# A change to a kernel

A Trainium2 kernel in raw Bass. Each change is traced through the code before it is run; then its result is given, and at the end why.

## The inputs

From the reference program:

~~~python
D_MODEL = 1024
BATCH = 1
SEQ = 256
DEPTH = 2
N_A_LAYERS = DEPTH // 2
N_B_LAYERS = DEPTH - N_A_LAYERS
POOL_WINDOWS = (2, 4, 8, 16)
N_POOL_GROUPS = len(POOL_WINDOWS)
POOL_GROUP = D_MODEL // N_POOL_GROUPS
HEAD_DIM = 128
N_HEADS = D_MODEL // HEAD_DIM
MOBA_BLOCK = 256
MOBA_TOPK = 3
Q_CHUNK = 64
D_FF = ((8 * D_MODEL // 3 + 255) // 256) * 256
ROPE_THETA = 10000.0
EPS = 1e-6
N_SUBLAYERS = 3
N_MOD = 3 * N_SUBLAYERS
MACARON_WEIGHT = 0.5
DEPTH_2 = 1
CHUNK = 64
Q_BLOCK = 128
SSM_WIDTH = 1024
SSM_GROUP = 16
SSM_GROUPS = SSM_WIDTH // SSM_GROUP
SSM_STATE = 64
DT_MIN = 1e-3
DT_MAX = 1e-1
MLA_HEADS = 16
QK_NOPE = 64
QK_ROPE = 32
V_HEAD = 64
Q_LORA = 256
KV_LORA = 256
MLA_WIDTH = MLA_HEADS * V_HEAD
ROPE_BASE = 10000.0
IN_SPLITS = (SSM_WIDTH, SSM_WIDTH, Q_LORA, KV_LORA, QK_ROPE, MLA_WIDTH, D_MODEL, D_MODEL)
IN_WIDTH = sum(IN_SPLITS)
_drawn_inputs = setup_inputs
def setup_inputs(seed=0):
    out = dict(first_inputs(seed))
    for name, value in second_inputs(seed + 1).items():
        if name != "x":
            out[name + "_2"] = value
    return out
def setup_inputs(seed=0):
    import zlib
    import numpy as np
    out = dict(_drawn_inputs(seed))
    spreads = {}
    factors = {'kv_norm': 5.585,
     'k_norm': 8.0,
     'q_norm': 8.0,
     'b_ada_2': 5.838,
     'g_pre_2': 8.0,
     'ssm_log_dt_2': 31.88,
     'ssm_a_re_2': 64.0,
     'ssm_a_im_2': 24.328,
     'ssm_b_re_2': 36.48,
     'ssm_b_im_2': 36.208,
     'ssm_c_re_2': 35.024,
     'ssm_c_im_2': 37.456,
     'b_glu_2': 64.0,
     'g_q_norm_2': 8.0,
     'g_kv_norm_2': 8.0,
     'g_post_2': 64.0}
    for name, (base, spread) in spreads.items():
        noise = np.random.default_rng([zlib.crc32(name.encode()), seed]).standard_normal(out[name].shape)
        drawn = base * np.exp(spread * noise) if base else spread * noise
        out[name] = __import__('jax').numpy.asarray(drawn.astype(out[name].dtype))
    for name, factor in factors.items():
        out[name] = (out[name] * factor).astype(out[name].dtype)
    return out
~~~

## The kernel

This version passes the check below. Parts that the changes do not touch are left out, as marked.

~~~python
from contextlib import ExitStack
import numpy as np
import concourse.bass as bass
from concourse import mybir
F32 = mybir.dt.float32
F32R = mybir.dt.float32r
I32 = mybir.dt.int32
ALU = mybir.AluOpType
ACT = mybir.ActivationFunctionType
AX = mybir.AxisListType.X
P = 128
D = 1024
KT = D // P
T = 256
# ... lines 15 to 31 left out
G_PRE, G_POOL = 4, 15
G_FIRST = [1, 1, 1, 0]
SEGMENTS = [[(1, "silu"), (3, "silu"), (1, "silu")]] * 2 + [[(1, "silu")] * 5] + [
    [(1, "silu"), (1, "c2"), (1, "c2"), (1, "c2"), (1, None)]]
G_FFN = [4, 16, 27, 38]
M_LAYER = [0, 88]
# ... lines 38 to 67 left out
for _name, _n in [("logdt", 32), ("lr", 32), ("li", 32), ("bias", N_MOD), ("norm_g", 48),
# ... lines 69 to 72 left out
CON, NC_ = {}, 0
for _name, _n in [("eps", 1), ("ident", 128), ("ones", 128), ("rot1", 128), ("cos1", T), ("sin1", T),
# ... lines 75 to 95 left out
def head_unit(f, n):
    return (UNIT["head2"] if f == 2 else FFN_BASE[f]) + n
def g_unit(f, j):
    return (head_unit(f, 0) if j < 2 else FFN_BASE[f]) + (2 * j if j < 2 else 3 * j - (2 if f in LATE else 1))
def u_unit(f, j):
    return (head_unit(f, 0) if j < 2 else FFN_BASE[f]) + (2 * j + 1 if j < 2 else 3 * j)
# ... lines 102 to 107 left out
def build_program(nc, stream, gstream, c_rows_d, k_tab_d, vecs_d, cons_d, mask2_d, band_d, xin, pos_d, ssm_bw, ssm_bn, ssm_c, out):
    with ExitStack() as ctx:
        def sb(name, shape, dt=F32):
            return ctx.enter_context(nc.sbuf_tensor(name, shape, dt))
        def sem(name):
            return ctx.enter_context(nc.semaphore(name))
# ... lines 114 to 128 left out
        cons = sb("cons", [P, NC_])
# ... lines 130 to 133 left out
        coef = sb("coef", [P, 9, 32])
        mods = sb("mods", [P, N_MOD])
        eps_root = sb("eps_root", [P, 1])[:]
# ... lines 137 to 144 left out
            kw = {names[i]: shape[i] for i in range(1, len(shape))}
            return v.rearrange(f"p ({' '.join(names)}) -> p {' '.join(names)}", **kw) if kw else v
        def region(kb, shape):
            return region_at(kb * 256, shape)
# ... lines 149 to 154 stand in the diff
        rx_late = rh[:, 0:T]
        a_rows = rh[0:32, T:T + 2 * P]
        kT = region(40, [HEADS_1, T])
        v1 = region(48, [2, D])
        t_buf = region(56, [KT, T])
        qT = region(64, [HEADS_1, T])
        band = region(44, [4, BAND + P])
        pool_z = region(64, [2, D])
        rope_t = region(60, [2, 2, T])
        k_raw, k_turned, k_cross = region(64, [2, D]), region(82, [D]), region(86, [D])
# ... lines 165 to 172 left out
        v2 = region(40, [2, D])
# ... lines 174 to 189 left out
        rot_t = [[rope_tab[:, a:a + 2].rearrange("p a t -> p (a t)") for a in (0, 2)],
                 [cons[:, CON["cos1"] + a:CON["cos1"] + a + 2 * T] for a in (0, 2 * T)]]
# ... lines 192 to 201 left out
        quad = ctx.enter_context(nc.psum_tensor("quad", [P, 4, 512], F32))
        tiles, nrm, av_bank = quad[:, 0:2], quad[:, 2], quad[:, 3]
        yT = [acc4[:, n // 2, (n % 2) * T:(n % 2 + 1) * T] for n in range(KT)]
        y_out = [nrm, av_bank]
# ... lines 206 to 215 left out
        landed = [sem(f"landed{i}") for i in range(LAND)]
        hi_done = sem("hi_done")
        lo_done = sem("lo_done")
        used = sem("used")
# ... lines 220 to 225 stand in the diff
        one_in, den_done = sem("one_in"), sem("den_done")
        c_in, mask_in, out_st = sem("c_in"), sem("mask_in"), sem("out_st")
        a_turned, a_copied, a_stored, a_in = sem("a_turned"), sem("a_copied"), sem("a_stored"), sem("a_in")
# ... lines 229 to 236 left out
        sq_done, nrm_done, rt_done = sem("sq_done"), sem("nrm_done"), sem("rt_done")
        t_done, xh_done, xl_done = sem("t_done"), sem("xh_done"), sem("xl_done")
# ... lines 239 to 242 left out
        csilu_done, ang_done, sin_done = sem("csilu_done"), sem("ang_done"), sem("sin_done")
# ... lines 244 to 257 left out
        base_done, coef_done = sem("base_done"), sem("coef_done")
# ... lines 259 to 270 left out
            eng.wait_ge(freed[who], n)
        def vec(name, a=0, n=1):
            return vecs[:, VEC[name] + a:VEC[name] + a + n]
        def con(name, n):
# ... lines 275 to 281 stand in the diff
        def wait_bank(eng, o):
            if o >= 2:
                who, n = freed_count(o - 2)
                eng.wait_ge(freed[who], n)
        def load_unit(sp, u, slot, i=0):
# ... lines 287 to 289 left out
        def split_hi(act, u, i=0):
            act.wait_ge(landed[u % LAND], i * (16 * 12 // LAND) + 16 * (u // LAND + 1))
            if u >= RING:
                act.wait_ge(used, i * 12 + (u - RING + 1))
            nc.scalar.copy(w_hi[:, u % RING], land[:, u % LAND]).then_inc(hi_done, 1)
        def split_lo(dve, u, i=0):
            dve.wait_ge(hi_done, i * 12 + (u + 1))
            nc.vector.tensor_tensor(w_lo[:, u % RING], land[:, u % LAND], w_hi[:, u % RING].bitcast(F32),
                                    ALU.subtract).then_inc(lo_done, 1)
# ... lines 299 to 310 left out
        def _(sp):
            def g_load(b, q, i=0):
                if b >= 2:
                    sp.wait_ge(g_done, i * 8 + 4 * (b - 2) + q + 1)
                sp.dma_start(g_land[:, b % 2, q], gstream[i * 2 + b][:, q]).then_inc(g_quarter[b % 2][q], 16)
            def g_load_block(b):
                for q in range(4):
                    g_load(b, q)
            def units(name, n):
# ... lines 320 to 333 stand in the diff
            sp.dma_start(cons[:, n_first:], cons_d[:, n_first:]).then_inc(con_in, 16)
            sp.dma_start(pos_i[64:P].bitcast(I32), pos_d).then_inc(pos_in, 16)
            sp.dma_start(band, band_d).then_inc(band_in, 16)
            for f in range(4):
# ... lines 338 to 342 left out
                if f == 3:
                    sp.wait_ge(ah_done, HEADS_1)
                    sp.dma_start(c_rows["c2"], c_rows_d[1:2].to_broadcast([P, D])).then_inc(c2_row_in, 16)
# ... lines 346 to 352 left out
                    for g in range(8):
                        sp.dma_start(a_rep[16 * g:16 * g + 16].rearrange("p f r n -> p f (r n)"),
                                     powers[g // 2, g % 2].unsqueeze(0).to_broadcast(
                                         [16, KT, P])).then_inc(a_in, 16)
                u = base + 5
                for part, (reps, vector) in enumerate(SEGMENTS[f]):
                    beside = b - 1 if G_FIRST[f] and part == 0 else None
                    for q in range(2 if beside is not None else 0):
                        g_load(beside, q)
                    with sp.Fori(0, reps) as i:
                        for m in range(4):
                            for s in range(3):
                                if vector and s < 2:
                                    if beside is not None and m >= 2:
                                        sp.wait_ge(g_done, 4 * beside + 2 * (2 * (m % 2) + s) + 1)
                                    g_load(b + m // 2, 2 * (m % 2) + s, i)
                                if beside is not None and (m, s) in ((0, 2), (1, 1)):
                                    g_load(beside, m + 2)
# ... lines 371 to 373 left out
                if f == 3:
                    sp.wait_ge(g_done, 4 * N_G)
                    sp.dma_start(bn, ssm_bn).then_inc(bn_in, 16)
                if f == 0:
                    for q in range(2):
                        g_load(G_POOL, q)
                load_unit(sp, u, u % LAND)
                if f == 0:
                    units("pool", 2)
                    for q in range(2, 4):
                        g_load(G_POOL, q)
# ... lines 385 to 397 left out
            sp.dma_start(con("mask", 3 * P), mask2_d).then_inc(mask_in, 16)
# ... lines 399 to 462 left out
        def _(pe):
            def sum_squares(n):
                if n:
                    pe.wait_ge(rt_done, n)
                for k in range(KT):
                    pe.wait_ge(sq_done, KT * n + k + 1)
                    m = nc.tensor.matmul(nrm[:, 0:T], ones, t_buf[:, k], start=(k == 0), stop=(k == KT - 1))
                m.then_inc(nrm_done, 1)
# ... lines 471 to 558 left out
            def pair_sums(e):
                for k in range(0, KT, 2):
                    pe.wait_ge(sq_pair, 4 * e + k // 2 + 1)
                    m = nc.tensor.matmul(late_sum, ones, t_buf[:, k], start=(k == 0), stop=(k == KT - 2))
                m.then_inc(nrm_done, 1)
# ... lines 564 to 568 left out
            def late_head(f, stage, beside=lambda: None):
# ... lines 570 to 573 left out
                first_units(head_unit(f, 0), [quad[:, b, 0:T + 2] for b in range(3)], *late_in[f], KT * stage,
                            between=lambda: (pair_sums(e), beside()))
                late_unit(f, 3, head_unit(f, 3), 0)
# ... lines 577 to 594 left out
            def ffn(f, stage, hi=x_hi, lo=x_lo):
# ... lines 596 to 599 left out
                first_units(base, [tiles[:, 0, 0:T], tiles[:, 0, T:2 * T], tiles[:, 1, 0:T]], hi, lo, KT * stage,
# ... lines 601 to 615 left out
            def attention(n0, groups, tile, qq, kk, vv, parts, vdim, ws, ready, beside, between):
                def scores(g):
# ... lines 618 to 620 left out
                    for h in range(2):
                        for qt, cols in SEEN:
                            m = nc.tensor.matmul(acc4[:, h, cols], qq[0:parts, 2 * g + h, qt * P:(qt + 1) * P],
                                                 kk[0:parts, 2 * g + h, 0:(qt + 1) * P], start=True, stop=True)
# ... lines 625 to 629 left out
                for g in range(groups):
# ... lines 631 to 645 left out
                    for h in range(2):
                        head = 2 * g + h
                        if vdim == P:
                            dst = tiles[:, tile(g) % 2, h * T:(h + 1) * T]
                        else:
                            dst = tiles[h * vdim:(h + 1) * vdim, tile(g) % 2, 0:T]
                        nc.tensor.matmul(dst, vv[:, 0, head * vdim:(head + 1) * vdim], pt[:, h, 0:T],
                                         start=True, stop=False)
                        m = nc.tensor.matmul(dst[:, P:T], vv[:, 1, head * vdim:(head + 1) * vdim], pt[:, h, T:T + P],
                                             start=False, stop=True)
# ... lines 656 to 661 stand in the diff
            keep_busy(5, cons[:, CON["ident"]:CON["ident"] + T])
            ffn(0, 0)
            pe.wait_ge(con_in, 16)
            sum_squares(1)
# ... lines 666 to 679 left out
            for n in range(KT):
# ... lines 681 to 683 left out
                nc.tensor.matmul(tiles[:, o % 2, 0:BAND], pool_z[:, 0, n * P:(n + 1) * P], band[:, g, 0:BAND],
                                 start=True, stop=False, skip_group_check=True)
                m = nc.tensor.matmul(tiles[:, o % 2, P:T], pool_z[:, 1, n * P:(n + 1) * P], band[:, g, BAND:],
# ... lines 687 to 710 left out
            for c, bank in enumerate((tiles[:, 0], tiles[:, 1], av_bank, acc4[:, 3])):
# ... lines 712 to 722 left out
            def q_rot(h):
                pe.wait_ge(q_out, h + 1)
                pe.wait_ge(q_sqd, h + 1)
                nc.tensor.matmul(qacc[h], con("rot1", P), qT[:, h], start=True, stop=True).then_inc(q_rotd, 1)
            def q_sum(half):
                pe.wait_ge(q_sqd, 4 * half + 4)
                for h in range(4):
                    for qt in range(2):
                        c = 3 * P + 8 * half + 2 * h + qt
                        m = nc.tensor.matmul(nrm[:, c:c + 1], q_sq[:, h, qt * P:(qt + 1) * P], ones[:, 0:1], start=True,
                                             stop=True)
                m.then_inc(q_sums, 1)
            def scores1(h):
# ... lines 736 to 740 left out
                nc.tensor.matmul(tiles[:, h % 2, 0:P], qT[:, h, 0:P], kT[:, h, 0:P], start=True, stop=True)
                nc.tensor.matmul(tiles[:, h % 2, P:3 * P], qT[:, h, P:T], kT[:, h], start=True,
                                 stop=True).then_inc(sc1_done, 1)
            def turn1(h):
# ... lines 745 to 747 left out
                for c in range(3):
                    m = nc.tensor.transpose(nrm[:, c * P:(c + 1) * P], sm1[:, h % 4, c * P:(c + 1) * P], ident)
# ... lines 750 to 845 left out
            def kvup_unit(n):
# ... lines 847 to 860 left out
                for tt in range(2):
                    m = products(pe, tiles[:, o % 2, tt * T:(tt + 1) * T],
# ... lines 863 to 927 left out
            pe.wait_ge(rt_done, 7)
            pe.wait_ge(sq_sum, KT - 2)
            nc.tensor.matmul(nrm[:, 0:T], ones, t_buf[:, 0], start=True, stop=False)
            pe.wait_ge(sq_done, KT * 8)
            nc.tensor.matmul(nrm[:, 0:T], ones, t_buf[:, KT - 1], start=False, stop=True).then_inc(nrm_done, 1)
        @block.scalar
        def _(act):
# ... lines 935 to 939 left out
            def split(name, a, b):
                for n in range(a, b):
                    split_hi(act, UNIT[name] + n)
            def squares(n, ready, last_unit=None, beside=None):
                nc.scalar.activation(eps_root, con("eps", 1), ACT.Sqrt)
                for k in range(KT):
                    ready(k)
                    nc.scalar.square(t_buf[:, k], x[:, k]).then_inc(sq_done, 1)
                    if beside is not None and k < KT - 1:
                        split_hi(act, beside + k)
                act.wait_ge(nrm_done, n + 1)
                nc.scalar.activation(rx, nrm[:, 0:T], ACT.Sqrt, bias=con("eps", 1), scale=1.0 / D).then_inc(rt_done, 1)
                if last_unit is not None:
                    split_hi(act, last_unit)
                if beside is not None:
                    split_hi(act, beside + KT - 1)
            def norm_hi(stage):
                for k in range(KT):
                    norm_hi_tile(stage, k, t_buf, x_hi)
            def norm_hi_tile(stage, k, t, hi):
                act.wait_ge(t_done, rows_before(stage) + k + 1)
                nc.scalar.activation(hi[:, k], t[:, k], ACT.Identity,
                                     bias=coef[:, stage, 8 + k:9 + k]).then_inc(xh_done, 1)
            def late_rows(f, stage, n, ready, before=None, after=None):
                nc.scalar.activation(eps_root, con("eps", 1), ACT.Sqrt)
                for k in range(KT):
                    ready(k)
                    nc.scalar.activation(late_in[f][0][:, k, 0:T], x[:, k], ACT.Identity,
                                         scale=coef[:, stage, k:k + 1]).then_inc(xh_done, 1)
# ... lines 969 to 979 stand in the diff
                    nc.scalar.activation(eps_root, con("eps", 1), ACT.Silu)
            def late_shifts(f, j, i, per, a=0, n=2):
                act.wait_ge(used, i * 3 * per + ((u_unit(f, j) if a + n > 1 else g_unit(f, j)) + 1))
                b = 2 * (j % 2) + a
                nc.scalar.copy(shift_s[:, j % 2, a:a + n], quad[:, b:b + n, T]).then_inc(shifts_out, 1)
            def late_silu(f, j, i, per):
                act.wait_ge(shifts_out, i * per + ((FFN_TILES + 1) * LATE.index(f) + j + 1))
                act.wait_ge(scaled_done, i * per + (FFN_TILES * LATE.index(f) + j + 1))
                nc.scalar.activation(gate_up[:, j % 2, 0], gate_up[:, j % 2, 0], ACT.Silu,
                                     bias=shift_s[:, j % 2, 0:1]).then_inc(silu_done, 1)
            def late_hi(f, j, i, per):
                nd = OWNER[:TILE[f"ffn{f}"]].count("d")
                act.wait_ge(freed["d"], i * per + (nd + j + 1))
                act.wait_ge(used, i * 3 * per + (FFN_BASE[f] + 3 * j) if j or per else head_unit(f, 0))
                nc.scalar.copy(h_hi[:, j % 2], gate_up[:, j % 2, 1]).then_inc(late_hh, 1)
            def ffn_late(f):
                base = FFN_BASE[f]
                j0 = 2
                for part, (reps, _) in enumerate(SEGMENTS[f]):
                    with act.Fori(0, reps) as i:
                        for m in range(4):
# ... lines 1001 to 1005 left out
                            split_hi(act, o_unit(f, j - 2), i)
                            late_silu(f, j - 2, i, 4)
                            split_hi(act, u_unit(f, j), i)
                            late_hi(f, j - 2, i, 4)
                            split_hi(act, u_unit(f, j) + 1, i)
# ... lines 1011 to 1017 left out
                split_hi(act, base + 65)
                late_silu(f, FFN_TILES - 1, 0, 0)
                split_hi(act, base + 66)
                late_shifts(f, FFN_TILES - 1, 0, 0, 1, 1)
                late_hi(f, FFN_TILES - 1, 0, 0)
            def silu_step(f, j, u, i, per):
# ... lines 1024 to 1028 left out
                nc.scalar.activation(silu_b[:, j % 2], tiles[:, j % 2, 0:T], ACT.Silu).then_inc(silu_done, 1)
            def key_steps(part, m):
# ... lines 1031 to 1036 left out
                elif (part, m) == (1, 0):
                    nc.scalar.activation(q_r[:, 0], q_r[:, 0], ACT.Sqrt, bias=con("eps", 1),
                                         scale=1.0 / HEAD_DIM).then_inc(k_rooted, 1)
                elif part == 1 and m >= 2 or part == 2 and m < 2:
                    act.wait_ge(k_factor, 1)
                    n = 4 * (part - 1) + m - 2
                    for c, tt, head in cols[4 * n:4 * n + 4]:
                        nc.scalar.activation(k_raw[:, tt, head], k_raw[:, tt, head], ACT.Identity,
                                             scale=q_r[:, 0, c:c + 1]).then_inc(k_scaled, 1)
# ... lines 1046 to 1048 left out
            def ffn(f, pre):
                base = FFN_BASE[f]
                for s in range(pre, 4):
                    split_hi(act, base + s)
                split_hi(act, base + 4)
                silu_step(f, 0, u_unit(f, 0), 0, 0)
                j0 = 2
                for part, (reps, _) in enumerate(SEGMENTS[f]):
                    with act.Fori(0, reps) as i:
                        for m in range(4):
                            u = g_unit(f, j0 + m)
                            for s in range(3):
                                split_hi(act, u + s, i)
# ... lines 1062 to 1065 left out
                split_hi(act, o_unit(f, 21))
# ... lines 1067 to 1070 left out
            def tile_of(name, n):
                return tiles[:, (TILE[name] + n) % 2, 0:T]
            def exps(n, g, ws, scale):
                sm, pt = ws[g % 2]
                act.wait_ge(mx_done, n + 1)
                for h in range(2):
                    for qt, cols in SEEN:
                        r = 2 * qt + h
                        nc.scalar.activation(sm[:, h, cols], sm[:, h, cols], ACT.Exp, bias=att_s[:, g % 2, 4 + r:5 + r],
                                             scale=scale, accum_out=att_s[:, g % 2, 8 + r:9 + r]).then_inc(ex_done, 1)
            def probs_t(n, g, ws, tile):
                sm, pt = ws[g % 2]
                act.wait_ge(pt_done, n + 1)
# ... lines 1084 to 1101 stand in the diff
            split("pool", 0, 2)
            split_hi(act, UNIT["ffn1"])
            squares(1, lambda k: act.wait_ge(x_upd, k + 1))
            norm_hi(1)
            split_hi(act, UNIT["ffn1"] + 1)
# ... lines 1107 to 1110 left out
            for tt in range(2):
                nc.scalar.copy(pool_z[:, tt, 512:D], acc4[:, 2 * tt + 1]).then_inc(pz_done, 1)
            split_hi(act, UNIT["ffn1"] + 2)
# ... lines 1114 to 1121 left out
            norm_hi(4)
            split_hi(act, UNIT["kv"] + 3)
            for h in range(16):
# ... lines 1125 to 1129 left out
                split_hi(act, UNIT["kv"] + h + 4)
# ... lines 1131 to 1143 left out
            squares(4, lambda k: act.wait_ge(x_upd, 2 * KT + k + 1), UNIT["q"] + 3)
            norm_hi(5)
            for c, bank in enumerate((tiles[:, 0], tiles[:, 1], av_bank, acc4[:, 3])):
                keys_out(c, bank)
            def q_evacuate(h):
                act.wait_ge(used, UNIT["q"] + h + 1)
                nc.scalar.activation(qT[:, h], qacc[h], ACT.Identity, scale=vec("q_norm")).then_inc(q_out, 1)
                if h == 4:
                    act.wait_ge(q_sums, 1)
                nc.scalar.square(q_sq[:, h % 4], qacc[h]).then_inc(q_sqd, 1)
            def q_root(half):
                act.wait_ge(q_sums, half + 1)
                c = 3 * P + 8 * half
                nc.scalar.activation(q_r[:, 0, 8 * half:8 * half + 8], nrm[:, c:c + 8], ACT.Sqrt, bias=con("eps", 1),
                                     scale=1.0 / HEAD_DIM).then_inc(q_roots, 1)
            def exp_head(h):
                act.wait_ge(shift1, h + 1)
                for qt, cols in ((0, slice(0, P)), (1, slice(P, 3 * P))):
                    nc.scalar.activation(sm1[:, h % 4, cols], sm1[:, h % 4, cols], ACT.Exp,
                                         bias=att1_s[:, 1, h % 2, qt:qt + 1], scale=q_r[:, 1, 2 * h + qt:2 * h + qt + 1],
                                         accum_out=att1_s[:, 2, h % 2, qt:qt + 1]).then_inc(exp1, 1)
            def probs_head(h):
# ... lines 1166 to 1168 left out
                nc.scalar.copy(pt1[:, h % 2], nrm[:, 0:3 * P]).then_inc(probc1, 1)
# ... lines 1170 to 1172 left out
            for h in range(3):
                q_evacuate(h)
                split_hi(act, UNIT["q"] + h + 4)
# ... lines 1176 to 1180 left out
            split_hi(act, UNIT["q"] + 7)
            exp_head(1)
            for h in range(2):
                q_evacuate(5 + h)
                split_hi(act, UNIT["q"] + 8 + h)
# ... lines 1186 to 1189 left out
            split_hi(act, UNIT["q"] + 10)
            out_hi(2)
            q_root(1)
            split_hi(act, UNIT["q"] + 11)
            for h in range(3, HEADS_1):
# ... lines 1195 to 1198 left out
                if h < 7:
                    split_hi(act, UNIT["o"] + h + 1)
# ... lines 1201 to 1204 left out
            squares(6, lambda k: act.wait_ge(x_upd, 4 * KT + k + 1), UNIT["lat"] + 3)
            norm_hi(7)
# ... lines 1207 to 1209 left out
            def ahead(n=1):
                for _ in range(n):
                    if next_unit[0] < N_UNITS:
                        split_hi(act, next_unit[0])
                        next_unit[0] += 1
            for n in range(4):
# ... lines 1216 to 1218 left out
                nc.scalar.square(lat_sq[:, n], lat_raw[:, n]).then_inc(lsq_done, 1)
# ... lines 1220 to 1227 left out
            for n in range(6):
                u_evacuate("u", n, n)
                if n == 1:
                    act.wait_ge(lsum_done, 1)
                    nc.scalar.activation(rh[:], nrm[:], ACT.Sqrt, bias=con("eps", 1),
                                         scale=1.0 / 256).then_inc(lrt_done, 1)
# ... lines 1234 to 1273 left out
            nc.scalar.activation(zm, zm, ACT.Silu).then_inc(zm_done, 1)
            def mla_hi(n):
                act.wait_ge(af_done, 4 + n + 1)
                nc.scalar.copy(a_hi[:, n], t_buf[:, n]).then_inc(ah_done, 1)
# ... lines 1278 to 1284 left out
            for i, (nm, n) in enumerate(GATES):
                o = TILE[nm] + n
                if nm == "zs":
                    evacuate(o, tile_of(nm, n), zs_t[:, n], ACT.Silu)
# ... lines 1289 to 1305 left out
            for n in range(KT):
                if n >= 2:
                    act.wait_ge(gv_done, n - 1)
                evacuate(TILE["glu"] + 2 * n, tile_of("glu", 2 * n), sig_t[:, n % 2], ACT.Sigmoid,
                         bias=vec("b_glu", 8 + n))
# ... lines 1311 to 1318 left out
            nc.scalar.activation(eps_root, con("eps", 1), ACT.Sqrt)
# ... lines 1320 to 1323 left out
            for n in range(KT):
                wait_tile(act, TILE["out"] + n)
                nc.scalar.square(t_buf[:, n], tile_of("out", n)).then_inc(sq_done, 1)
                evacuate(TILE["out"] + n, tile_of("out", n), o_raw[:, n], ACT.Identity, scale=coef[:, 8, n:n + 1])
                ahead()
            act.wait_ge(nrm_done, 8)
            nc.scalar.activation(rx, nrm[:, 0:T], ACT.Sqrt, bias=con("eps", 1), scale=1.0 / D).then_inc(rt_done, 1)
        @block.vector
        def _(dve):
            chain = [0]
            blocks = [G_PRE]
# ... lines 1335 to 1339 left out
            def g_part(b, q, vector, i=0):
                rows = g_land[:, b % 2, q]
                dve.wait_ge(g_quarter[b % 2][q], i * 16 + 16 * (b // 2 + 1))
                V.scalar_tensor_tensor(out=rows, in0=rows, scalar=1.0, in1=c_rows[vector], op0=ALU.mult, op1=ALU.mult,
                                       accum_out=mods[:, bass.ds(i * 8 + (4 * b + q), 1)]).then_inc(g_done, 1)
            def g_block(b):
                for q in range(4):
                    g_part(b, q, "silu")
            def hidden(f, j, i, per):
# ... lines 1349 to 1351 left out
                V.tensor_tensor(hid[:, j % 2], silu_b[:, j % 2], tiles[:, j % 2, T:2 * T],
# ... lines 1353 to 1360 left out
            def late_scale(f, j, i, per):
                dve.wait_ge(shifts_out, i * per + ((FFN_TILES + 1) * LATE.index(f) + j + 1))
                b = 2 * (j % 2)
                V.tensor_tensor(gate_up[:, j % 2], quad[:, b:b + 2, 0:T], rx_late.unsqueeze(1).to_broadcast([P, 2, T]),
# ... lines 1365 to 1381 left out
            def late_shift(stage, e):
                sh = coef[:, stage, 8:16].unsqueeze(2).to_broadcast([P, KT, 2])
                hi, lo = late_in[LATE[e]]
                V.tensor_copy(hi[:, :, T:T + 2], sh).then_inc(shift_cols, 1)
                dve.wait_ge(shift_cols, 2 * e + 1)
                V.tensor_tensor(lo[:, :, T:T + 2], sh, hi[:, :, T:T + 2].bitcast(F32),
                                ALU.subtract).then_inc(shift_cols, 1)
            def late_rows(f, stage, n):
# ... lines 1390 to 1392 left out
                    V.scalar_tensor_tensor(out=lo[:, k, 0:T], in0=x[:, k], scalar=coef[:, stage, k:k + 1],
                                           in1=hi[:, k, 0:T].bitcast(F32), op0=ALU.mult,
                                           op1=ALU.subtract).then_inc(xl_done, 1)
                for k in range(0, KT, 2):
# ... lines 1397 to 1405 stand in the diff
                if isinstance(weight, float):
                    link(V.tensor_scalar(coef[:, stage, 16:24], coef[:, stage, 24:32], 1.0, weight, ALU.add, ALU.mult))
# ... lines 1408 to 1422 stand in the diff
            def norm_t(stage):
                for k in range(KT):
                    norm_tile(stage, k, t_buf)
                for k in range(KT):
                    norm_lo(stage, k, t_buf, x_hi, x_lo)
            def norm_tile(stage, k, t, factor=rx):
                V.scalar_tensor_tensor(out=t[:, k], in0=x[:, k], scalar=coef[:, stage, k:k + 1], in1=factor,
                                       op0=ALU.mult, op1=ALU.mult).then_inc(t_done, 1)
# ... lines 1431 to 1439 left out
            def power_part(n):
                k, part = divmod(n, 4)
                w, new = (wt[:, k - 1] if k else bw), wt[:, k]
                if part == 0:
# ... lines 1444 to 1446 left out
                    V.tensor_tensor(w_m[0], w, a_rep[:, :, 0].unsqueeze(2).to_broadcast([P, KT, 2, 64]), ALU.mult)
                elif part == 1:
                    link(V.tensor_tensor(w_m[1], w, a_rep[:, :, 1].unsqueeze(2).to_broadcast([P, KT, 2, 64]), ALU.mult))
# ... lines 1450 to 1454 left out
            def out_part(n):
                k, part = divmod(n, 4)
                w = ca[:, :, :, k - 1] if k else c_raw
                fr, fi = (ssm_s[:, n].unsqueeze(1).unsqueeze(3).to_broadcast([P, 2, 32, 16])
# ... lines 1459 to 1474 left out
            def ffn(f, stage, pre, gate_col, ahead_units, next_stage):
                base, b, late = FFN_BASE[f], G_FFN[f], f in LATE
                if not late:
                    for s in range(pre, 5):
                        split_lo(dve, base + s)
# ... lines 1480 to 1485 left out
                for part, (reps, vector) in enumerate(SEGMENTS[f]):
                    if f == 3 and part == 1:
                        dve.wait_ge(g_done, 4 * b)
                        dve.wait_ge(c2_row_in, 16)
                    with dve.Fori(0, reps) as i:
                        for m in range(4):
# ... lines 1492 to 1495 left out
                            for s in range(3):
                                if not made:
                                    split_lo(dve, u + s + (1 if late else 0), i)
# ... lines 1499 to 1502 left out
                                if G_FIRST[f] and part == 0 and m < 2 and s != 1:
                                    g_part(b - 1, 2 * m + s // 2, vector)
                                if vector and s == 1:
                                    g_part(b + m // 2, 2 * (m % 2), vector, i)
# ... lines 1507 to 1514 left out
                            if vector:
                                g_part(b + m // 2, 2 * (m % 2) + 1, vector, i)
                    j0 += 4 * reps
                    b += 2 * reps if vector else 0
                blocks[0] = b
                if late:
# ... lines 1521 to 1523 left out
                    if f == 1:
                        norm_coef(3)
# ... lines 1526 to 1529 left out
                split_lo(dve, o_unit(f, 21))
                if f == 0:
                    dve.wait_ge(base_done, 1)
                    for q in range(2):
                        g_part(G_POOL, q, "silu")
# ... lines 1535 to 1540 left out
                for u in ahead_units[:1 if late else 2]:
                    split_lo(dve, u)
# ... lines 1543 to 1548 left out
                        dve.wait_ge(used, base + 66)
                    update(k, yT[k], stage, x_upd)
                if next_stage is not None:
                    norm_coef(next_stage)
# ... lines 1553 to 1567 stand in the diff
            for k in range(KT):
                norm_lo(0, k, t_buf, x_hi, x_lo)
            def rng(name, a, b):
                return range(UNIT[name] + a, UNIT[name] + b)
            def split(units):
                for u in units:
                    split_lo(dve, u)
            ffn(0, 0, 3, 16, [*rng("pool", 0, 2), UNIT["ffn1"]], 1)
            g_part(G_POOL, 2, "silu")
            root(1)
            for k in range(0, KT, 2):
                for c in range(2):
                    norm_tile(1, k + c, t_buf)
                for c in range(2):
                    norm_lo(1, k + c, t_buf, x_hi, x_lo)
            gate_coef(1, 40, vec("pool_scale", 0, 8))
            g_part(G_POOL, 3, "silu")
            blocks[0] += 1
            norm_coef(2)
            late_shift(2, 0)
            split_lo(dve, UNIT["ffn1"] + 1)
            for k in range(KT):
                wait_tile(dve, TILE["pool"] + k)
                update(k, tiles[:, k % 2, 0:T], 1, freed["d"])
            split_lo(dve, UNIT["ffn1"] + 2)
            late_rows(1, 2, 2)
            ffn(1, 2, 4, 64, rng("head2", 0, 3), None)
            norm_coef(4)
            late_rows(2, 3, 3)
            for k in range(KT):
                norm_tile(4, k, t_buf, rx_late)
                if k:
                    norm_lo(4, k - 1, t_buf, x_hi, x_lo)
                if k in (1, 4):
                    split_lo(dve, UNIT["kv"] + 1 + k // 4)
            norm_lo(4, KT - 1, t_buf, x_hi, x_lo)
            split_lo(dve, UNIT["kv"] + 3)
            for h in range(16):
# ... lines 1606 to 1620 left out
                split_lo(dve, UNIT["kv"] + h + 4)
            def key_steps(part, m):
                if (part, m) == (0, 2):
                    dve.wait_ge(k_tab_in, 16)
                    link(V.tensor_tensor(k_cos, k_cos, k_gain.unsqueeze(1).to_broadcast([P, 2, P]), ALU.mult))
                elif (part, m) == (0, 3):
                    link(V.tensor_tensor(k_sin, k_sin, k_gain_rot.unsqueeze(1).to_broadcast([P, 2, P]), ALU.mult))
# ... lines 1628 to 1630 left out
                elif part in (2, 3):
# ... lines 1632 to 1634 left out
                    if m == 0:
                        dve.wait_ge(k_scaled, HEADS_1 * (tt + 1))
                        link(V.tensor_tensor(turned, k, k_cos[:, tt].unsqueeze(1).to_broadcast([P, HEADS_1, P]),
                                             ALU.mult))
                    elif m < 3:
                        a, b = (0, 64) if m == 1 else (64, 0)
                        link(V.tensor_tensor(cross[:, :, a:a + 64], k[:, :, b:b + 64],
                                             k_sin[:, tt, a:a + 64].unsqueeze(1).to_broadcast([P, HEADS_1, 64]),
# ... lines 1643 to 1647 left out
            def scores_max(n, g, ws):
                sm, pt = ws[g % 2]
                scale = QK_2 ** -0.5
# ... lines 1651 to 1653 left out
                V.tensor_tensor(sm, acc4[:, 0:2, 0:3 * P], con("mask", 3 * P).unsqueeze(1).to_broadcast([P, 2, 3 * P]),
# ... lines 1655 to 1658 left out
                V.tensor_scalar(att_s[:, g % 2, 4:8], att_s[:, g % 2, 0:4], -scale, None, ALU.mult).then_inc(mx_done, 1)
            def normalise(n, g, ws):
# ... lines 1661 to 1663 left out
                for qt, cols in SEEN:
                    part = sm[:, :, cols]
                    m = V.tensor_tensor(part, part, att_s[:, g % 2, 12 + 2 * qt:14 + 2 * qt].unsqueeze(2).to_broadcast(
# ... lines 1667 to 1680 left out
            def max_head(h, half=None):
# ... lines 1682 to 1684 left out
                V.tensor_tensor(sm1[:, h % 4], tiles[:, h % 2, 0:3 * P], con("mask", 3 * P), ALU.add).then_inc(masked1, 1)
# ... lines 1686 to 1769 left out
            dve.wait_ge(g_done, 4 * N_G)
            link(V.tensor_tensor(coef[:, 8, 24:32], mods[:, 176:184], vec("bias", 176, 8), ALU.add))
# ... lines 1772 to 1794 left out
            def q2_turn(g):
                o = TILE["qup"] + g
                wait_tile(dve, o)
                V.tensor_tensor(q2[:, 2 * g:2 * g + 2], tiles[:, o % 2].rearrange("p (h t) -> p h t", h=2),
                                q_tab.unsqueeze(1).to_broadcast([P, 2, T]), ALU.mult).then_inc(freed["d"], 1)
# ... lines 1800 to 1805 left out
            def att2_out(g):
                wait_tile(dve, att2_tile(g))
                V.tensor_copy(ym[:, g], tiles[:, att2_tile(g) % 2, 0:T]).then_inc(freed["d"], 1)
# ... lines 1809 to 1827 left out
            for n in range(KT):
                V.tensor_tensor(t_buf[:, n], ym[:, n], zm[:, n], ALU.mult).then_inc(af_done, 1)
            dve.wait_ge(af_done, 4 + KT)
            def ssm_part(n):
# ... lines 1832 to 1848 left out
                elif part in (1, 2):
                    for j in range(8):
                        mag = ssm_s[:, 19, 8 * k + j:8 * k + j + 1].to_broadcast([P, NCH])
# ... lines 1852 to 1872 left out
            for i, (nm, n) in enumerate(GATES):
                ahead()
                if i < 2:
                    for k in range(4 * i, 4 * i + 4):
                        a_part(k, t_buf[:, k], 13 + k, al_done)
# ... lines 1878 to 1886 left out
            for n in range(KT):
                wait_tile(dve, TILE["glu"] + 2 * n + 1)
                wait_freed(dve, TILE["glu"] + 2 * n)
                V.scalar_tensor_tensor(out=gel_at(n), in0=tiles[:, (TILE["glu"] + 2 * n + 1) % 2, 0:T],
# ... lines 1891 to 1900 left out
            for n in range(KT):
                wait_tile(dve, TILE["brs"] + n)
                V.tensor_tensor(gel_at(n), tiles[:, (TILE["brs"] + n) % 2, 0:T], gs_t[:, n],
# ... lines 1904 to 1912 left out
            dve.wait_ge(sq_done, KT * 7 + 1)
            for n in range(1, KT - 1):
                dve.wait_ge(sq_done, KT * 7 + n + 1)
                V.tensor_tensor(t_buf[:, 0], t_buf[:, 0], t_buf[:, n], ALU.add).then_inc(sq_sum, 1)
                dve.wait_ge(sq_sum, n)
            root(7)
            for n, (a, b) in enumerate(LAST):
                V.tensor_tensor(o_raw[:, a:b], o_raw[:, a:b], rx.unsqueeze(1).to_broadcast([P, b - a, T]),
# ... lines 1921 to 1924 left out
        def _(pool):
# ... lines 1926 to 1943 left out
            def reduce_angle(th, out_s, out_c, tmp, tmp2, tmp3):
                for out_, quarter in ((out_s, 0.0), (out_c, 0.25)):
# ... lines 1946 to 1948 left out
                    a = th
                    for part in (-6.28125, -0.0019350051879882812, -(TWO_PI - 6.28125 - 0.0019350051879882812)):
                        link(G.tensor_scalar(tmp3, tmp, part, None, ALU.mult))
                        link(G.tensor_tensor(tmp2, a, tmp3, ALU.add))
# ... lines 1953 to 1958 stand in the diff
            pool.wait_ge(act_s, 1)
            G.tensor_tensor(S(2), lr, S(0), ALU.mult).then_inc(ang_done, 1)
            link(G.tensor_tensor(S(7), li, S(0), ALU.mult))
            reduce_angle(S(7), S(4), S(3), S(8), S(9), S(15))
# ... lines 1963 to 1990 left out
            for table, n in ((base_t, CH), (chunk_t, NCH // CH)):
# ... lines 1992 to 1994 left out
                while w < n:
                    cmul([table[:, c, :, w:2 * w] for c in range(2)], [table[:, c, :, 0:w] for c in range(2)],
                         [p[:, c].unsqueeze(2).to_broadcast([P, 32, w]) for c in range(2)], tmp[:, :, 0:w])
# ... lines 1998 to 2007 left out
            link(G.tensor_scalar(theta[R], tmp_a[R], con("invf", 1)[R], None, ALU.mult))
# ... lines 2009 to 2021 left out
            def table_step(k):
                j = slice(8 * k, 8 * k + 8)
                a = [base_t[:, c, j].unsqueeze(2).to_broadcast([P, 8, NCH // CH, CH]) for c in range(2)]
                b = [chunk_t[:, c, j].unsqueeze(3).to_broadcast([P, 8, NCH // CH, CH]) for c in range(2)]
# ... lines 2026 to 2044 left out
def turned(w):
    return np.concatenate([w, w[..., -16:], w[..., -32:-16]], axis=-1)
def ffn_units(f, w_in, w_out):
    gate_up, rows = columns(w_in), w_out.reshape(FFN_TILES, P, D)
    out = np.empty((66, P, WIDTH), w_in.dtype)
    for j in range(FFN_TILES):
        first = head_unit(f, 0) if j < 2 else FFN_BASE[f]
# ... lines 2052 to 2057 left out
def constants():
# ... lines 2059 to 2075 left out
    put("mask", np.concatenate([causal[:, 0, 0:P], causal[:, 1]], axis=1))
    blocks = np.where(k // 64 <= q // 64, 0.0, -1e30).astype(np.float32)
    mask2 = np.concatenate([blocks[:, 0, 0:P], blocks[:, 1]], axis=1)
# ... lines 2079 to 2087 left out
    c[64:P, CON["invf"]] = np.tile(np.concatenate([-inv2, inv2]), 2)
    c[:, CON["eps"]] = EPS
    put("eye16", np.tile(np.eye(16, dtype=np.float32), (8, 1)))
    return c, mask2, band
def kernel(**inp):
# ... lines 2093 to 2097 left out
    parts = [
# ... lines 2099 to 2101 left out
        ffn2[0:4], a["w_kv"][:, D:].reshape(KT, P, D), a["w_kv"][:, :D].reshape(KT, P, D), ffn2[4:],
        columns(a["w_q"][0]), a["w_o"][0].reshape(KT, P, D),
# ... lines 2104 to 2114 left out
        columns(w_in2[:, 3616:4640]),
        columns(a["w_glu_2"][0]).reshape(2, KT, P, WIDTH)[::-1].transpose(1, 0, 2, 3).reshape(16, P, WIDTH),
        columns(a["w_br_ssm_2"][0]),
        columns(a["w_out_2"][0]),
# ... lines 2119 to 2127 stand in the diff
        states(a["ssm_a_im_2"][0]), tiled(bias), tiled(a["norm_g"]), tiled(a["pool_scale"]), tiled(a["kv_norm"]),
        tiled(a["q_norm"]), tiled(a["g_pre_2"]), tiled(a["ssm_d_2"]), tiled(a["b_glu_2"]),
        tiled(a["g_q_norm_2"]), tiled(a["g_kv_norm_2"]), tiled(a["g_post_2"])], axis=1)
    ssm_bw = np.zeros((2, KT, P, 64), np.float32)
# ... lines 2132 to 2142 left out
    cons, mask2, band = constants()
    turn = lambda name: cons[0:64, CON[name]:CON[name] + T].T.reshape(2, P, 64).transpose(1, 0, 2)
    k_tab = np.concatenate([turn("cos1"), turn("cos1"), -turn("sin1"), turn("sin1")], axis=2)
    k_tab = k_tab.reshape(P, 2, 2, P).transpose(0, 2, 1, 3).reshape(P, 4 * P)
    gain = np.tile(a["k_norm"], (P, 1))
    k_tab = np.concatenate([k_tab, gain, np.roll(gain, 64, axis=1)], axis=1)
    arrays = {
        "stream": stream, "gstream": gstream, "c_rows": np.concatenate([a["c"], a["c_2"]]),
        "k_tab": k_tab, "vecs": vecs, "cons": cons, "mask2": mask2, "band": band,
# ... lines 2152 to 2162 left out
    return r.results[0]["out_t"].transpose(1, 0, 2).reshape(D, T).T.reshape(1, T, D)
~~~

## The check

Each version is built for the chip and then run in the instruction-level simulator with its race detector on. The run must end, and the outputs must be finite and agree with the reference within bounds. A version can fail by a data race, a semaphore race, a deadlock, NaN or inf, wrong values, a read of memory that it has not written, or a refusal by the build. The simulator fills memory that was never written with NaN and refuses most reads of bytes that still belong to an earlier tile.

## Change 1, to the kernel above

~~~diff
--- before.py
+++ after.py
@@ -149,6 +149,7 @@
         rx = region(36, [T])
         g_land = region(0, [2, 4, D])
         c_rows = {"silu": region(78, [D]), "c2": region(32, [D])}
+        c_row, one_row, silu_probe = region(32, [D])[0:1], region(92, [P])[0:1], region(93, [1])[0:1]
         silu_b = region(36, [2, T])
         hid = region(38, [2, T])
         gate_up = region(36, [2, 2, T])
@@ -220,6 +221,7 @@
         g_quarter = [[sem(f"g_quarter{i}{q}") for q in range(4)] for i in range(2)]
         g_done = sem("g_done")
         c_row_in, c2_row_in = sem("c_row_in"), sem("c2_row_in")
+        one_made, c_spread = sem("one_made"), sem("c_spread")
         vec_in, con_in, x_in, pos_in = sem("vec_in"), sem("con_in"), sem("x_in"), sem("pos_in")
         y_bank = sem("y_bank")
         band_in, pz_done = sem("band_in"), sem("pz_done")
@@ -275,7 +277,7 @@
             return cons[:, CON[name]:CON[name] + n]
         ident, ones = con("ident", P), con("ones", P)
         cos1, sin1 = con("cos1", T), con("sin1", T)
-        STAGE = [(M_LAYER[0], 8 + M_LAYER[0], ("norm_g", 0)), (24, 32, ("norm_g", 8)), (48, 56, ("norm_g", 16)),
+        STAGE = [(M_LAYER[0] + 8, M_LAYER[0], ("norm_g", 0)), (24, 32, ("norm_g", 8)), (48, 56, ("norm_g", 16)),
                  (88, 96, ("norm_g", 24)), (M_KV, M_KV + 8, ("kv_norm", 0)), (112, 120, ("norm_g", 32)),
                  (136, 144, ("norm_g", 40)), (M_2, M_2 + 8, ("g_pre", 0))]
         N_STAGES = len(STAGE)
@@ -320,14 +322,16 @@
                 for u in range(UNIT[name], UNIT[name] + n):
                     load_unit(sp, u, u % LAND)
             n_first = CON["ones"] + P
+            sp.dma_start(c_row, c_rows_d[0:1]).then_inc(c_row_in, 16)
+            sp.dma_start(x[:], xin).then_inc(x_in, 16)
+            sp.dma_start(cons[:, 0:n_first], cons_d[:, 0:n_first]).then_inc(one_in, 16)
+            g_load_block(0)
             sp.dma_start(vecs[:], vecs_d).then_inc(vec_in, 16)
-            sp.dma_start(c_rows["silu"], c_rows_d[0:1].to_broadcast([P, D])).then_inc(c_row_in, 16)
-            g_load_block(0)
-            sp.dma_start(cons[:, 0:n_first], cons_d[:, 0:n_first]).then_inc(one_in, 16)
-            sp.dma_start(x[:], xin).then_inc(x_in, 16)
             g_load_block(1)
-            g_load_block(2)
+            for q in range(3):
+                g_load(2, q)
             load_unit(sp, 0, 0)
+            g_load(2, 3)
             g_load_block(3)
             for k in range(1, LAND):
                 load_unit(sp, k, k)
@@ -656,6 +660,11 @@
                     m.then_inc(part_done, 1)
                     if 0 < g < groups - 2:
                         beside(g)
+            pe.wait_ge(one_made, 1)
+            pe.wait_ge(c_row_in, 16)
+            for h in range(2):
+                m = nc.tensor.matmul(tiles[:, h], one_row, c_row[:, h * 512:(h + 1) * 512], start=True, stop=True)
+            m.then_inc(c_spread, 1)
             pe.wait_ge(one_in, 16)
             sum_squares(0)
             pe.wait_ge(g_done, 4 * G_PRE - 2)
@@ -969,11 +978,11 @@
                 for k in range(KT):
                     nc.scalar.square(t_buf[:, k], x[:, k]).then_inc(sq_done, 1)
                 split_hi(act, head_unit(f, 3))
-                split_hi(act, head_unit(f, 4))
                 if before is not None:
                     before()
                 act.wait_ge(nrm_done, n + 1)
                 nc.scalar.activation(rx_late, late_sum, ACT.Sqrt, bias=con("eps", 1), scale=1.0 / D).then_inc(rt_done, 1)
+                split_hi(act, head_unit(f, 4))
                 if after is not None:
                     after()
                 else:
@@ -1084,18 +1093,25 @@
                 if g >= 2:
                     wait_tile(act, tile(g - 2))
                 nc.scalar.copy(pt, acc4[:, 2:4, 0:384]).then_inc(pe_done, 1)
+            act.wait_ge(one_made, 1)
+            nc.scalar.activation(silu_probe, one_row[:, 0:1], ACT.Silu)
+            act.wait_ge(c_spread, 1)
+            nc.scalar.activation(c_rows["silu"], tiles.rearrange("p a t -> p (a t)"), ACT.Silu).then_inc(csilu_done, 1)
+            act.wait_ge(x_in, 16)
+            for k in range(KT):
+                nc.scalar.square(t_buf[:, k], x[:, k]).then_inc(sq_done, 1)
+            act.wait_ge(one_in, 16)
+            nc.scalar.activation(eps_root, con("eps", 1), ACT.Sqrt)
+            act.wait_ge(nrm_done, 1)
+            nc.scalar.activation(rx, nrm[:, 0:T], ACT.Sqrt, bias=con("eps", 1), scale=1.0 / D).then_inc(rt_done, 1)
             act.wait_ge(vec_in, 16)
-            act.wait_ge(c_row_in, 16)
-            nc.scalar.activation(c_rows["silu"], c_rows["silu"], ACT.Silu).then_inc(csilu_done, 1)
             link(nc.scalar.activation(ssm_s[:, 0], vec("logdt", 0, 32), ACT.Exp))
             act.wait_ge(ang_done, 1)
             link(nc.scalar.activation(ssm_s[:, 1], ssm_s[:, 2], ACT.Exp))
-            act.wait_ge(one_in, 16)
-            squares(0, lambda k: act.wait_ge(x_in, 16))
             split_hi(act, 0)
             split_hi(act, 1)
+            norm_hi(0)
             split_hi(act, 2)
-            norm_hi(0)
             act.wait_ge(ang_done, 2)
             nc.scalar.activation(ssm_s[:, 5:7], ssm_s[:, 3:5], ACT.Sin).then_inc(sin_done, 1)
             ffn(0, 3)
@@ -1397,9 +1413,9 @@
                     dve.wait_ge(sq_done, KT * n + k + 2)
                     V.tensor_tensor(t_buf[:, k], t_buf[:, k], t_buf[:, k + 1], ALU.add).then_inc(sq_pair, 1)
                 split_lo(dve, head_unit(f, 3))
-                split_lo(dve, head_unit(f, 4))
                 dve.wait_ge(rt_done, n + 1)
                 link(V.reciprocal(rx_late, rx_late))
+                split_lo(dve, head_unit(f, 4))
             def gate_coef(stage, col, weight):
                 dve.wait_ge(g_done, 4 * blocks[0])
                 link(V.tensor_tensor(coef[:, stage, 24:32], mods[:, col:col + 8], vec("bias", col, 8), ALU.add))
@@ -1408,15 +1424,21 @@
                 else:
                     link(V.scalar_tensor_tensor(out=coef[:, stage, 16:24], in0=coef[:, stage, 24:32], scalar=1.0,
                                                 in1=weight, op0=ALU.add, op1=ALU.mult))
-            def norm_coef(stage):
+            def norm_scale(stage, parts):
                 sh, sc, (gname, g0) = STAGE[stage]
-                dve.wait_ge(g_done, 4 * blocks[0])
+                dve.wait_ge(g_done, parts)
                 link(V.tensor_tensor(coef[:, stage, 24:32], mods[:, sc:sc + 8], vec("bias", sc, 8), ALU.add))
                 link(V.scalar_tensor_tensor(out=coef[:, stage, 0:8], in0=coef[:, stage, 24:32], scalar=1.0,
                                             in1=vec(gname, g0, 8), op0=ALU.add, op1=ALU.mult))
+            def norm_shift(stage, parts):
+                sh = STAGE[stage][0]
+                dve.wait_ge(g_done, parts)
                 V.tensor_tensor(coef[:, stage, 8:16], mods[:, sh:sh + 8], vec("bias", sh, 8),
                                 ALU.add).then_inc(coef_done, 1)
                 dve.wait_ge(coef_done, stage + 1)
+            def norm_coef(stage):
+                norm_scale(stage, 4 * blocks[0])
+                norm_shift(stage, 4 * blocks[0])
             def root(n):
                 dve.wait_ge(rt_done, n + 1)
                 link(V.reciprocal(rx, rx))
@@ -1553,15 +1575,20 @@
                 for u in ahead_units[1 if late else 2:]:
                     split_lo(dve, u)
             dve.wait_ge(csilu_done, 1)
+            g_block(0)
+            root(0)
+            g_block(1)
             dve.wait_ge(vec_in, 16)
-            for b in range(G_PRE - 1):
-                g_block(b)
-                if b == 1:
-                    root(0)
+            norm_scale(0, 8)
+            g_block(2)
             split_lo(dve, 0)
-            g_block(G_PRE - 1)
-            norm_coef(0)
-            for k in range(KT):
+            for q in range(4):
+                if q == 2:
+                    norm_tile(0, 0, t_buf)
+                    norm_tile(0, 1, t_buf)
+                g_part(3, q, "silu")
+            norm_shift(0, 16)
+            for k in range(2, KT):
                 norm_tile(0, k, t_buf)
             split_lo(dve, 1)
             split_lo(dve, 2)
@@ -1953,6 +1980,7 @@
                         a = tmp2
                     link(G.tensor_scalar(tmp2, tmp2, quarter * TWO_PI, 3.1415925, ALU.add, ALU.min))
                     link(G.tensor_scalar(out_, tmp2, -3.1415925, None, ALU.max))
+            G.memset(one_row, 1.0).then_inc(one_made, 1)
             S = lambda n: ssm_s[:, n]
             lr, li = vec("lr", 0, 32), vec("li", 0, 32)
             pool.wait_ge(vec_in, 16)
@@ -2119,9 +2147,11 @@
     ]
     stream = np.concatenate(parts)
     blocks = lambda w: w.reshape(D, -1, 4, P).transpose(1, 3, 2, 0)
-    gstream = np.concatenate([blocks(a["ada_w"][0]), blocks(a["kv_ada_w"]), blocks(a["ada_w"][1]),
+    ada = a["ada_w"][0]
+    gstream = np.concatenate([blocks(ada[:, D:2 * D]), blocks(ada[:, 0:D]), blocks(ada[:, 2 * D:]), blocks(a["kv_ada_w"]), blocks(a["ada_w"][1]),
                               blocks(a["w_ada_2"][0])])
-    bias = np.concatenate([a["ada_b"][0], a["kv_ada_b"], a["ada_b"][1], a["b_ada_2"][0]])
+    ada_b = a["ada_b"][0]
+    bias = np.concatenate([ada_b[D:2 * D], ada_b[0:D], ada_b[2 * D:], a["kv_ada_b"], a["ada_b"][1], a["b_ada_2"][0]])
     states = lambda v: v.reshape(32, P).T
     vecs = np.concatenate([
         states(np.repeat(a["ssm_log_dt_2"][0], 64)), states(a["ssm_a_re_2"][0]),
~~~

### Trace

1. Hunks in diff order.
 - New views: `c_row` (partition 0, 32 to 36 KiB), `one_row` (92 KiB), `silu_probe` (93 KiB).
 - New semaphores `one_made`, `c_spread`.
 - `STAGE[0]` becomes (8, 0), so shift is at 8 and scale at 0.
 - SP: one row of c is loaded instead of a broadcast, x and cons come first, vecs come after block 0, and unit 0 is moved before g quarter (2,3).
 - PE: two K=1 matmuls into `tiles` banks 0 and 1.
 - Late head: `head_unit(f, 4)` splits move behind the root on ACT and on DVE.
 - ACT start: a Silu probe, Silu from PSUM to `c_rows["silu"]`, inlined squares, `norm_hi(0)` before `split_hi(act, 2)`.
 - DVE: `norm_coef` is split into `norm_scale` and `norm_shift`, and the start-up is reordered.
 - Pool: `G.memset(one_row, 1.0)`.
 - Host: the first 2*D ada columns and biases are swapped.

2. Host swap against the indices. `blocks` makes blocks of 4*128 = 512 columns. `ada[:, D:2*D]` gives blocks 0 and 1, which fill mods 0 to 7. `ada[:, 0:D]` gives blocks 2 and 3, mods 8 to 15. The remainder starts at mods 16, where `ffn(0, 0, 3, 16, ...)` reads its gate column. Before, shift was at 0 and scale at 8; now scale at 0 and shift at 8, as `STAGE[0]` says. The bias is swapped in the same way, so the values agree.

3. Are the K=1 matmuls legal? `one_row` is [1,128] and `c_row[:, h*512:(h+1)*512]` is [1,512]. The output is [128,512] fp32, which is 2048 bytes, one bank. Each has `start=True, stop=True` in its own bank. The product is 1.0 times c on each partition. PE waits for `one_made` 1 and `c_row_in` 16, covering both operands.

4. Does the Silu read of `tiles` collide with later PE writes? ACT waits `c_spread` 1, whose increment is on the second matmul; the Trainium skill's TensorE page states that matmuls complete in program order, so both banks are covered. `sum_squares(0)` writes `nrm`, which is quad bank 2, another bank. `keep_busy` stands behind `pe.wait_ge(g_done, 4 * G_PRE - 2)`, that is 14, and DVE makes no g part before `csilu_done` 1. That wait protects banks 0 and 1.

5. Could the scratch at 32, 92 and 93 KiB be overwritten early? Pool writes `one_row` and next waits for `vec_in`, then `act_s` 1, which comes from the ACT Exp issued behind the `c_spread` wait. g_land ends at 32 KiB and `rx` begins at 36 KiB. `c_rows["c2"]` is loaded only at f == 3. Other users of 92 KiB are in lines left out.

6. Does the SP order deadlock? g(2,0..2) wait for g_done 1, 2, 3; unit 0 has no ring wait visible; g(2,3) waits for 4; g(3,q) waits for 5 to 8. DVE makes 1 to 4 from block 0, then `root(0)` needs `rt_done` 1. That comes from ACT after x_in, one_in and nrm_done 1, all fed by the first three DMAs. DVE then makes 5 to 8 from block 1, loaded without waits. `vec_in` is issued before block 1. No cycle.

7. ACT start-up: `sq_done` reaches 8 by eight squares, `nrm_done` 1 follows, and `rt_done` becomes 1. `con("eps", 1)` is read after `one_in` 16. The counts match `squares(0, ...)`, which it replaces.

8. DVE scale half: `norm_scale(0, 8)` waits g_done 8, so mods 0 to 7 are complete, and `vec_in` was waited for. It writes coef[:, 0, 24:32] and coef[:, 0, 0:8], each through `link`. `norm_tile(0, 0)` reads coef[:, 0, 0:1] and `rx`, both ready after `root(0)`.

9. DVE shift half. In block 3, at q == 2, g_done stands at 14 and DVE issues `norm_tile(0, 0, t_buf)` and `norm_tile(0, 1, t_buf)`, each with `.then_inc(t_done, 1)`. Then come parts 15 and 16, and only after them `norm_shift(0, 16)` writes coef[:, 0, 8:16]. What does the consumer of `t_done` read? `norm_hi_tile`:
 - `act.wait_ge(t_done, rows_before(stage) + k + 1)`
 - the activation with `bias=coef[:, stage, 8 + k:9 + k]`.
 For stage 0, k = 0 and 1, ACT waits for at most t_done 1 and 2 (no stage precedes stage 0) and reads coef columns 8 and 9. Those increments happen before the shift write. Previously `norm_coef(0)`, with its wait on `coef_done` 1, preceded every `norm_tile`, so t_done carried the shift too. That ordering is gone for two tiles.

10. Does another ACT wait order the read behind `norm_shift`? The waits before `norm_hi(0)` are one_made, c_spread, x_in, one_in, nrm_done 1, vec_in, act_s 1 (in `link`), ang_done 1, act_s 2 (in `link`), and those in `split_hi(act, 0)` and `split_hi(act, 1)`. Unit 1 is issued after `g_load_block(3)`, whose last wait is g_done 8. So `landed[1]` proves g_done 8, not 16, and nothing about `coef_done`. PE's `nrm_done` 1 comes from x and cons. Pool's `ang_done` 1 depends on `act_s` and vecs. None reaches `norm_shift`. ACT never waits for `coef_done` here.

11. Middle and last trips: for k = 2, `norm_tile(0, 2)` follows `norm_shift`, which waits `coef_done` 1, so t_done 3 covers coef column 10. For k = 7, t_done 8 is also covered. Only k = 0 and 1 are open.

12. Which value arrives? Unit 1 is queued behind the four quarters of block 3, and ACT copies it before `norm_hi(0)`. The shift may therefore usually be written in time, which makes correct numbers plausible. That is timing only. Read early, the bytes would be unwritten NaN.

13. Late head: ACT's moved `split_hi` of head unit 4 follows `nrm_done`. PE makes that in `pair_sums`, between head units 0 to 2, before `late_unit(f, 3, ...)`. DVE's `split_lo` of unit 4 waits for hi_done in the same unit order. No cycle in the printed lines.

14. Weighing. The swapped columns, the K=1 spread and the bank reuse close. The unordered pair is the DVE write of coef[:, 0, 8:16] and the ACT bias reads of columns 8 and 9. It exists on every schedule; NaN would need the early read, which the queue of block 3 and unit 1 makes less likely. The race detector is expected to report a data race in SBUF first.

Verdict before the run: it fails with a data race (chance of passing: 7 in 100).

### Result

The version failed with a data race.

~~~text
RaceCondition: Single-core race (core 0)
WRITE(coef) without proper synchronization with prior op READ(coef) which is Activation instruction #17, but this WRITE is only synchronized with Activation instructions through #15.
Prior Instruction I-11569 : ACT Activation wait:S[t_done]>=1 out=[dt.float32r@xs_hi_set:[[2064, 128], [1, 256]]] in=[dt.float32@arena_set+14336:[[23936, 128], [1, 256]], dt.float32@coef_set+8:[[288, 128], [1, 1]], 1, 0] func=ActivationFunctionType.Identity  update:S[xh_done]++1
Current Instruction I-14149 : DVE TensorTensor wait:S[g_done]>=16 out=[dt.float32@coef_set+8:[[288, 128], [1, 8]]] in=[dt.float32@mods_set+8:[[184, 128], [1, 8]], dt.float32@vecs_set+104:[[389, 128], [1, 8]]] op=AluOpType.add  update:S[coef_done]++1
~~~

## Trying a fix

Steps 9 and 10 found it: Activation #17 is stage 0's first bias read (`t_done` 1, coef_set+8), while the DVE write behind `g_done` 16 knows ACT only through #15. ACT must wait for `coef_done` 1; this keeps both early `norm_tile` calls.

~~~diff
--- before.py
+++ after.py
@@ -1111,4 +1111,5 @@
             split_hi(act, 0)
             split_hi(act, 1)
+            act.wait_ge(coef_done, 1)
             norm_hi(0)
             split_hi(act, 2)
~~~

The first `coef_done` increment is on the shift write, so all eight bias reads now follow it. Later increments stand behind DVE's own wait for that first one, so the count is safe. DVE needs only `split_hi(act, 0)` from ACT before `norm_shift`, already issued, so no cycle shows in the printed lines. The remaining risk is a second fault hidden by the first, such as another user of 92 or 93 KiB in left-out lines. Chance of passing: 86 in 100.

The patched version passed the check.

The run confirms the patch in the simulator; it was not run on a chip. The wait cures the fault and adds no more order than the bias reads need. It gives up nothing of the change: both early `norm_tile` calls stay. The forecast's "DVE needs only `split_hi(act, 0)` from ACT" is false: DVE also needs `csilu_done` and `rt_done` 1, both of which ACT signals ahead of the new wait.

## Why change 1 failed

The deciding rule is in the Trainium skill's architecture overview: engines run in parallel and order each other only through semaphores. Before the change, `norm_coef(0)` and its wait on `coef_done` stood before every `norm_tile`, so `t_done` carried the shift as well as the tile. A chip can be harmed too, since ACT could take a bias not yet written (not run).

The trace in hindsight. The forecast before the first run was right. Step 9 decided it, and step 10 checked that no other ACT wait helps. The `t_done` threshold rested on the left-out `rows_before`; the wait printed in the message confirms it.

Step 12 misjudged the order when it said that the shift "may therefore usually be written in time". In the reported run the simulator met the read first. Unit 1's load stands behind a wait for `g_done` 8 in `g_load_block(3)`, while the shift needs 16. Step 14 repeats the misjudgment with "less likely". Step 8 credits `root(0)` with too much: it makes only `rx` ready, and the scale column comes from `norm_scale(0, 8)`, which stands later on DVE.

The pass of the patched version settles, for the simulator, the doubts on the column swap, the K=1 matmuls, the scratch at 32, 92 and 93 KiB, the SP order and the moved late-head splits.

To carry over. When a producer is hoisted above another write on its engine, check whether the consumer's wait on that producer had also been its only cover for the other write, here the bias columns of the same `coef` stage.
